# A change to a kernel

A Trainium2 kernel in raw Bass for eight cores. Each change is traced through the code before it is run; then its result is given, and at the end why.

## The inputs

From the reference program:

~~~python
D_MODEL = 1024
BATCH = 8
SEQ = 2048
DEPTH = 4
DEC_BATCH = 128
DEC_SEQ = 8
PAST_LEN = 16384
N_MIXERS = 3
N_A = (DEPTH + 2) // 3
N_B = (DEPTH + 1) // 3
N_C = DEPTH // 3
CONV_W = 3
CHUNK = 128
B_HEADS = 4
B_HEAD_DIM = D_MODEL // B_HEADS
POOL_WINDOWS = (2, 4, 8, 16)
POOL_GROUPS = len(POOL_WINDOWS)
POOL_GROUP_DIM = D_MODEL // POOL_GROUPS
POOL_STATE = max(POOL_WINDOWS) - 1
D_FF = 2816
EPS = 1e-6
def setup_inputs(seed: int = 0) -> dict:
    key = jax.random.key(seed)
    ks = jax.random.split(key, 24)
    nrm = lambda k, shape, s: jax.random.normal(k, shape, jnp.float32) * s
    D = D_MODEL
    return {
        "x_prompt": nrm(ks[0], (BATCH, SEQ, D), 1.0),
        "x_sample": nrm(ks[1], (DEC_BATCH, DEC_SEQ, D), 1.0),
        "state_shortconv": nrm(ks[2], (N_A, DEC_BATCH, CONV_W - 1, D), 1.0),
        "state_pool": nrm(ks[3], (N_C, DEC_BATCH, POOL_STATE, D), 1.0),
        "state_ffnconv": nrm(ks[4], (DEPTH, DEC_BATCH, CONV_W - 1, D_FF), 1.0),
        "g_mix": 1.0 + nrm(ks[5], (DEPTH, D), 0.05),
        "g_ffn": 1.0 + nrm(ks[6], (DEPTH, D), 0.05),
        "g_final": 1.0 + nrm(ks[7], (D,), 0.05),
        "a_w_in": nrm(ks[8], (N_A, D, 3 * D), D ** -0.5),
        "a_conv": nrm(ks[9], (N_A, CONV_W, D), CONV_W ** -0.5),
        "a_w_out": nrm(ks[10], (N_A, D, D), D ** -0.5),
        "b_w_in": nrm(ks[11], (N_B, D, 2 * D), D ** -0.5),
        "b_g_v": 1.0 + nrm(ks[12], (N_B, D), 0.05),
        "b_w_s": nrm(ks[13], (N_B, B_HEADS, CHUNK, CHUNK), CHUNK ** -0.5),
        "b_bias": 1.0 + nrm(ks[14], (N_B, B_HEADS, CHUNK), 0.1),
        "b_w_out": nrm(ks[15], (N_B, D, D), D ** -0.5),
        "c_w_group": nrm(ks[16], (N_C, POOL_GROUPS, POOL_GROUP_DIM, POOL_GROUP_DIM), POOL_GROUP_DIM ** -0.5),
        "c_scale": 1.0 + nrm(ks[17], (N_C, D), 0.1),
        "f_w_up": nrm(ks[18], (DEPTH, D, 2 * D_FF), D ** -0.5),
        "f_conv": nrm(ks[19], (DEPTH, CONV_W, D_FF), CONV_W ** -0.5),
        "f_conv_b": nrm(ks[20], (DEPTH, D_FF), 0.02),
        "f_w_down": nrm(ks[21], (DEPTH, D_FF, D), D_FF ** -0.5),
    }
~~~

## The kernel

This version passes the check below. Parts that the changes do not touch are left out, as marked.

~~~python
from contextlib import ExitStack
import numpy as np
import concourse.bass as bass
import concourse.mybir as mybir
from concourse.bass_utils import run_bass_kernel_spmd
F32 = mybir.dt.float32
BF16 = mybir.dt.bfloat16
ALU = mybir.AluOpType
AF = mybir.ActivationFunctionType
D = 1024
KC = 8
DFF = 2816
MC = 22
DEPTH = 4
EPS = 1e-6
SEQ = 2048
NSEQ = 16
DSEQ = 8
TP = 1024
T0 = TP + NSEQ * DSEQ
NCORES = 8
WIN = (2, 4, 8, 16)
PV_GM = 0
PV_GF = 32
PV_GFIN = 64
PV_AC = 72
PV_CS = 120
PV_FC = 128
PV_FB = 392
PV_N = 480
def _kp(w, cols):
    k = w.shape[0] // 128
    return np.ascontiguousarray(w[:, cols].reshape(k, 128, -1).transpose(1, 0, 2))
LANES = ((0, 512), (512, 512), (1024, 128))
RING = 132
NLOADSEM = 16
def load_plan():
    plan = []
    for i in range(DEPTH):
        kind = i % 3
        if kind == 0:
            plan += [("ain", i, jc, 24) for jc in range(KC)]
            plan += [("out", i, q, 16) for q in range(4)]
        elif kind == 1:
            plan += [("bv", i, h, 32) for h in range(2)]
            plan += [("bu", i, q, 16) for q in range(4)]
            plan += [("out", i, q, 16) for q in range(4)]
        else:
            plan.append(("cg", i, 0, 16))
        plan += [("up", i, m, 16) for m in range(MC)]
        plan += [("dn", i, mo, 22) for mo in range(KC)]
    return plan
def pack_stream(inp):
    parts = []
    for kind, i, x, _ in load_plan():
# ... lines 56 to 73 left out
    return np.concatenate(parts, axis=1)
class Piece:
    __slots__ = ("kind", "key", "eng", "us", "info", "after", "left", "nexts", "rank", "takes", "gives",
                 "signals", "start", "end", "ready", "load", "order", "frees", "late")
    def __init__(self, kind, key, eng, us, rank, info):
        self.kind, self.key, self.eng, self.us, self.rank, self.info = kind, key, eng, us, rank, info
        self.after, self.nexts, self.late = [], [], []
        self.takes = self.gives = self.load = None
        self.signals = ()
        self.frees, self.order = False, None
        self.start = self.end = self.ready = 0.0
class Order:
    def __init__(self):
        self.pieces = []
        self.by = {}
        self.nth = {}
        self.loads = load_plan()
        self.first_load = {(k, i, x): j for j, (k, i, x, _) in enumerate(self.loads)}
    def add(self, kind, key, eng, us, after=(), rank=5, takes=None, gives=None, signals=(), load=None, late=(), **info):
        p = Piece(kind, key, eng, us, rank, info)
        p.takes, p.gives, p.signals, p.load = takes, gives, signals, load
        p.after = [a for a in after if a is not None]
        p.late = list(late)
        self.pieces.append(p)
        self.by[(kind,) + key] = p
        return p
    def lanes(self):
        mm = (0.2158, 0.2158, 0.0558)
        self.tail = [None, None, None]
        self.kept = {}
        for pi in range(2):
            for t in range(3 if pi == 0 else 2):
                self.lane(pi, t, mm[t])
    def pe(self, kind, key, us, t, **kw):
        p = self.add(kind, key, "pe", us, rank=(1, 3, 2)[t], t=t, **kw)
        if self.tail[t] is not None:
            p.after.append(self.tail[t])
        self.tail[t] = p
        return p
    def cost(self, t, wide, narrow):
        return wide if t < 2 else narrow
    def lane(self, pi, t, mm):
        sq = []
        for c in range(KC):
            ld = self.add("xin", (pi, c, t), "sp", self.cost(t, 0.8, 0.25),
                          after=[self.by.get(("yst", pi - 1, c, t))], rank=t, signals=(f"xin{c}_{t}",), pi=pi, c=c, t=t)
            sq.append(ld)
        self.squares(pi, "m0", t, sq)
        for i in range(DEPTH):
            kind = i % 3
            name = f"m{i}"
            if kind == 0:
                h = self.norm(pi, name, t, PV_GM + i * 8, "h")
                inner = self.conv(pi, i, t, "ain", KC, h, mm)
                res = self.outs(pi, i, t, "out", inner, mm, KC)
            elif kind == 1:
                h = self.norm(pi, name, t, PV_GM + i * 8, "h")
                inner = self.spatial(pi, i, t, h, mm)
                res = self.outs(pi, i, t, "out", inner, mm, KC)
            else:
                h = self.norm(pi, name, t, PV_GM + i * 8, "pool")
                res = self.groups(pi, i, t, h, mm)
            self.squares(pi, f"f{i}", t, res)
            h = self.norm(pi, f"f{i}", t, PV_GF + i * 8, "h")
            inner = self.conv(pi, i, t, "up", MC, h, mm)
            res = self.outs(pi, i, t, "dn", inner, mm, MC)
            self.squares(pi, f"m{i + 1}", t, res)
        self.norm(pi, f"m{DEPTH}", t, PV_GFIN, "y")
    def squares(self, pi, name, t, src):
        key = (pi, name, t)
        both = self.by.get(("res", pi, 2, "cg", 7, t)) if name == "f2" else None
        last = None
        for c in range(KC):
            s = self.add("sq", key + (c,), "act", self.cost(t, 0.55, 0.23), after=[src[c]], rank=1 if c == 7 else 4,
                         takes="sq" if 0 < c < 7 else None, signals=("sq",), c=c, t=t, name=name, pi=pi,
                         src=src[c].kind, skey=src[c].key)
            if c == 0:
                last = s
            elif c < 7:
                last = self.add("acc", key + (c,), "dve", self.cost(t, 0.75, 0.35), after=[last, s, both if c == 6 else None],
                                rank=3 if c == 6 else 4, gives=s, signals=("acc",), c=c, t=t, pi=pi, name=name)
        self.add("stat", key, "pe", self.cost(t, 0.43, 0.12), after=[last, s], rank=0, takes="st",
                 signals=("grp",), t=t)
    def norm(self, pi, name, t, goff, where):
        key = (pi, name, t)
        rs = self.add("rsq", key, "act", self.cost(t, 3.9, 3.2), after=[self.by[("stat",) + key]], rank=0,
                      gives=self.by[("stat",) + key], signals=("ln", "rs"), t=t)
        out = []
        before = None
        for c in range(KC):
            if where == "pool":
                hin = self.add("phin", (pi, t, c), "act", 0.2, after=[self.by.get(("phout",) + self.before_lane(pi, t) + (c,))],
                               rank=2, takes="hf", signals=("phin",), pi=pi, t=t, c=c)
                g = c // 2
                us = self.cost(t, 2.9 if g else 2.3, 1.0 + 0.35 * (g + 1))
                p = self.add("pool", (pi, t, c), "dve", us, after=[rs, hin, before], rank=4, signals=("nrm",),
                             key3=key, pi=pi, t=t, c=c, goff=goff)
                self.add("phout", (pi, t, c), "act", 0.2, after=[p], rank=2, gives=hin, signals=("phout",), pi=pi, t=t, c=c)
            else:
                p = self.add("nrm", key + (c,), "dve", self.cost(t, 0.75, 0.35), after=[rs, before],
                             rank=4, signals=("nrm",), where=where, c=c, t=t, goff=goff, pi=pi)
                if where == "y":
                    self.add("yst", (pi, c, t), "sp", 2.0, after=[p], rank=t, signals=(f"yst{c}_{t}",), pi=pi, c=c, t=t)
            before = p
            out.append(p)
        return out
    def before_lane(self, pi, t):
        if t == 2:
            return (None, 2)
        return (pi, 0) if t == 1 else (pi - 1, 1)
    def conv(self, pi, i, t, kind, count, h, mm):
        inner = []
        for m in range(count):
# ... lines 187 to 257 left out
    def outs(self, pi, i, t, kind, inner, mm, nk):
        res = []
        cuts = ((0, 8),) if nk == KC else ((0, 8), (8, 15), (15, 22))
        for mo in range(KC):
# ... lines 262 to 269 left out
                    first = g
                g.info["first"] = first
            g.frees = kind == "dn" or mo % 2 == 1
            res.append(self.add("res", key, "dve", self.cost(t, 0.7, 0.3), after=[g], rank=1 if mo == 7 else 3, gives=first,
                                signals=("res",), t=t, mo=mo, scale=None, grp=first, last=g))
        return res
    def groups(self, pi, i, t, d, mm):
        res = []
        for c in range(KC):
            key = (pi, i, "cg", c, t)
            g = self.pe("cg", key, 2 * mm, after=[d[c | 1]], takes="O", signals=("grp",),
                        load=(pi, self.first_load["cg", i, 0]), t=t, c=c, pi=pi)
            g.frees = c == 7
            res.append(self.add("res", key, "dve", self.cost(t, 0.75, 0.35), after=[g], rank=1 if c == 7 else 3, gives=g,
                                signals=("res",), t=t, mo=c, scale=PV_CS + c, grp=g, last=g))
        return res
    def arrange(self):
        pools = {"E": [0, 1], "L": [2, 3, 4], "O": [5, 6], "st": [7], "gt": [0, 1, 2], "sq": [0, 1], "hf": [0, 1]}
# ... lines 288 to 290 left out
        self.nloads = 2 * npass
# ... lines 292 to 299 left out
                if p.frees:
                    users[p.load] += 1
        self.at_tile, pos = [], 0
        for j in range(self.nloads):
            n = self.loads[j % npass][3]
            if pos + n > RING:
                pos = 0
            self.at_tile.append(pos)
            pos += n
        self.load_after = [None] * self.nloads
        used_up = [None] * self.nloads
        nextload, oldest = 0, 0
        dma_free = 3.0
        engines = {k: 0.0 for k in ("pe", "act", "dve", "sp")}
        waiting = {k: [] for k in engines}
        self.order = {k: [] for k in engines}
        running = []
        now = 0.0
        for p in self.pieces:
            if p.left == 0:
                waiting[p.eng].append(p)
        left = len(self.pieces)
        def shares_room(a, b):
            na, nb = self.loads[a % npass][3], self.loads[b % npass][3]
            return self.at_tile[a] < self.at_tile[b] + nb and self.at_tile[b] < self.at_tile[a] + na
        while left:
# ... lines 326 to 334 left out
            for eng in engines:
                if engines[eng] > now + 1e-9:
                    continue
                best = None
                for p in waiting[eng]:
                    if p.ready > now + 1e-9:
                        continue
# ... lines 342 to 344 left out
                        continue
                    if p.takes is not None and not any(f[0] <= now + 1e-9 for f in free[p.takes]):
                        continue
                    rank = (p.rank, p.ready)
                    if best is None or rank < best[0]:
                        best = (rank, p)
                if best is None:
                    continue
                p = best[1]
                waiting[eng].remove(p)
                if p.takes is not None:
                    f = min(free[p.takes])
                    free[p.takes].remove(f)
                    held[p] = (p.takes, f[1])
                    p.info["place"], p.info["before"] = f[1], f[2]
                p.start, p.end = now, max([now + p.us] + [q.end + 0.3 for q in p.late])
                p.order = len(self.order[eng])
                self.order[eng].append(p)
                engines[eng] = p.end
                running.append(p)
            ahead = [e for e in engines.values() if e > now + 1e-9]
            ahead += [p.end for p in running if p.end > now + 1e-9]
            for eng in engines:
                for p in waiting[eng]:
                    if p.ready > now + 1e-9:
                        ahead.append(p.ready)
                    if p.load is not None and landed[p.load] is not None and landed[p.load] > now + 1e-9:
                        ahead.append(landed[p.load])
                    if p.takes is not None:
                        ahead += [f[0] for f in free[p.takes] if f[0] > now + 1e-9]
            assert ahead, ("stuck", now, left, [(p.kind, p.key) for e in waiting for p in waiting[e]][:12])
            now = min(ahead)
            done = [p for p in running if p.end <= now + 1e-9]
            running = [p for p in running if p.end > now + 1e-9]
            for p in done:
# ... lines 380 to 388 left out
                for q in p.nexts:
                    q.left -= 1
                    q.ready = max(q.ready, p.end + (0.0 if q.eng == p.eng else 0.1))
                    if q.left == 0:
                        waiting[q.eng].append(q)
        self.span = now
        for eng, order in self.order.items():
# ... lines 396 to 400 left out
    def count(self, ev, kind, *key):
        return self.nth[ev, kind, key]
    def of(self, p, ev):
        return self.nth[ev, p.kind, p.key]
def fm(v):
    n = v.shape[-1] // 128
    a = v.reshape(v.shape[:-1] + (n, 128))
    return np.moveaxis(a, -1, 0)
def pack_pvec(inp):
    pv = np.zeros((128, PV_N), np.float32)
    pv[:, PV_GM:PV_GM + 32] = fm(inp["g_mix"]).reshape(128, 32)
    pv[:, PV_GF:PV_GF + 32] = fm(inp["g_ffn"]).reshape(128, 32)
    pv[:, PV_GFIN:PV_GFIN + 8] = fm(inp["g_final"]).reshape(128, 8)
    pv[:, PV_AC:PV_AC + 48] = fm(inp["a_conv"]).reshape(128, 48)
    pv[:, PV_CS:PV_CS + 8] = fm(inp["c_scale"]).reshape(128, 8)
    pv[:, PV_FC:PV_FC + 264] = fm(inp["f_conv"]).reshape(128, 264)
    pv[:, PV_FB:PV_FB + 88] = fm(inp["f_conv_b"]).reshape(128, 88)
    return pv
def pack_pbc(inp):
    pb = np.zeros((128, 2048), np.float32)
    pb[:, 0:1024] = np.broadcast_to(inp["b_g_v"][0][None, :], (128, 1024))
    bias = inp["b_bias"][0]
    pb[:, 1024:1536] = np.broadcast_to(bias.reshape(1, 512), (128, 512))
    bs = np.tile(bias[:, 0:8], (1, 16))
    pb[:, 1536:2048] = np.broadcast_to(bs.reshape(1, 512), (128, 512))
    return pb
FREES = {"vcp": "vcp", "gmul": "gmul", "amul": "mul", "head": "hout", "umul": "mul", "vn": "vn", "sb": "sb",
         "bmul": "mul", "res": "res", "rsq": "ln", "acc": "acc", "phout": "phout"}
class Waits:
    def __init__(self, eng, sems):
        self.eng = eng
        self.sems = sems
        self.seen = {}
    def wait_ge(self, name, value):
        if value > self.seen.get(name, 0):
            self.eng.wait_ge(self.sems[name], value)
            self.seen[name] = value
def build_nc(ncols):
    nc = bass.Bass("TRN2", target_bir_lowering=False)
    def din(name, shape):
        return nc.dram_tensor(name, list(shape), F32, kind="ExternalInput").ap()
    def dout(name, shape):
        return nc.dram_tensor(name, list(shape), F32, kind="ExternalOutput").ap()
# ... lines 444 to 446 left out
    st_f = din("st_f", (128, DEPTH, MC, 34))
    st_p = din("st_p", (128, KC, 255))
    pvec = din("pvec", (128, PV_N))
    pbc = din("pbc", (128, 2048))
# ... lines 451 to 457 left out
    O = Order()
    O.lanes()
    O.arrange()
    of, by = O.of, O.by
    loads = O.loads
    npass = len(loads)
    with ExitStack() as es:
        def sb(name, shape, dt=F32):
            return es.enter_context(nc.sbuf_tensor(name, list(shape), dt))
        X = sb("X", (128, KC, T0))
        H = sb("H", (128, KC, T0), BF16)
        IN = [sb(f"IN{t}", (128, MC * n), BF16) for t, (_, n) in enumerate(LANES)]
        WR = sb("WR", (128, RING * 128), BF16)
        G = [sb(f"G{r}", (128, 514)) for r in range(3)]
        T = [sb(f"T{r}", (128, 512)) for r in range(3)]
        SQ = [sb(f"SQ{r}", (128, 512)) for r in range(2)]
        ACC = sb("ACC", (128, T0))
        RS = sb("RS", (128, T0))
        POOLSC = sb("POOLSC", (128, 1936))
        STA = sb("STA", (128, 2, KC, 34))
        STF = sb("STF", (128, DEPTH, MC, 34))
        STP = sb("STP", (128, KC, 255))
        PV = sb("PV", (128, PV_N))
        PBC = sb("PBC", (128, 1536))
        VNF = sb("VNF", (128, D))
        ONES = sb("ONES", (128, 128), BF16)
        CORR = sb("CORR", (128, 4, 16))
        IOT = sb("IOT", (128, 16))
        WMT = sb("WMT", (128, 4, 128), BF16)
        WMTS = sb("WMTS", (128, 4, 128), BF16)
        SS = sb("SS", (128, 9, 4))
        EPSB = sb("EPSB", (128, 1))
        WIN0 = sb("WIN0", (128, 1))
        JUNK = sb("JUNK", (128, 2, 512), BF16)
        PS = es.enter_context(nc.psum_tensor("PS", [128, 8, 512], F32))
        INNER = [IN[t][:, :].rearrange("p (m t) -> p m t", m=MC) for t in range(3)]
        VN = [IN[t][:, 8 * n:16 * n].rearrange("p (n f) -> p n f", f=D) for t, (_, n) in enumerate(LANES)]
        WMF = IN[1][:, 4096:5120].bitcast(F32).rearrange("p (h t) -> p h t", h=4)
        WMSF = IN[1][:, 5120:6144].bitcast(F32).rearrange("p (h t) -> p h t", h=4)
        HFR = [POOLSC[:, 528 * r:528 * (r + 1)] for r in range(2)]
        HFS = [POOLSC[:, 528 * r + 1:528 * r + 369].rearrange("p (s t) -> p s t", s=NSEQ) for r in range(2)]
        WSUM = POOLSC[:, 1056:1568]
        WSUMS = [POOLSC[:, o:o + 368].rearrange("p (s t) -> p s t", s=NSEQ) for o in (1056, 1568)]
        GVB = PBC[:, 0:1024]
        BB = PBC[:, 1024:1536].rearrange("p (h t) -> p h t", h=4)
# ... lines 503 to 536 left out
        S = {n: es.enter_context(nc.semaphore(f"s_{n}")) for n in names}
        block = es.enter_context(nc.Block())
        def pvc(off):
            return PV[:, off:off + 1]
        def sample(ap):
            return ap.rearrange("p (s t) -> p s t", t=DSEQ)
        def place_free(w, p):
            q = p.info["before"]
            if q is not None:
                w.wait_ge(FREES[q.kind], of(q, FREES[q.kind]))
        def kept_before(w, p, conv):
            d = p.info
            pi, t = O.before_lane(d["pi"], d["t"])
            q = by.get(("hout", pi, d["i"], conv, d["m"], t))
            w.wait_ge("d_sta" if conv == "ain" else "d_stf", 16)
            if q is not None:
                w.wait_ge("hout", of(q, "hout"))
        def chunk_normed(w, pi, name, t, c):
            p = by.get(("nrm", pi, name, t, c))
            w.wait_ge("nrm", of(p, "nrm"))
        def pe_program(e):
            w = Waits(e, S)
            def weights(p, k):
                j = p.load
                w.wait_ge(f"w{j % NLOADSEM}", 16 * (j // NLOADSEM + 1))
                lo = O.at_tile[j] * 128
                return WR[:, lo:lo + loads[j % npass][3] * 128].rearrange("p (k n) -> p k n", k=k)
            for p in O.order["pe"]:
# ... lines 565 to 601 left out
                elif p.kind == "bv":
                    wv = weights(p, KC)
                    c0 = d["nt"] * 128
                    for k in range(KC):
                        chunk_normed(w, d["pi"], "m1", t, k)
                        ins = e.matmul(PS[:, d["place"], :], lhsT=H[:, k, c0:c0 + 128], rhs=wv[:, k, :],
                                       start=k == 0, stop=k == KC - 1)
                    ins.then_inc(S["grp"], 1)
                elif p.kind == "bs":
                    dc = d["dc"]
                    w.wait_ge("const", 5)
                    wm = WMT if t < 2 else WMTS
                    for a, nt in enumerate(d["tiles"]):
                        w.wait_ge("vn", O.count("vn", "vn", d["pi"], nt))
                        ins = e.matmul(PS[:, d["place"], a * 128:(a + 1) * 128], lhsT=VN[t][:, a, dc * 128:(dc + 1) * 128],
                                       rhs=wm[:, dc // 2, :], start=True, stop=True)
                    ins.then_inc(S["grp"], 1)
                elif p.kind == "cg":
                    c = d["c"]
                    g, eh = c // 2, c % 2
                    wv = weights(p, 8)
                    for ch in range(2):
                        w.wait_ge("nrm", O.count("nrm", "pool", d["pi"], t, 2 * g + ch))
                        ins = e.matmul(PS[:, d["place"], 0:n], lhsT=wv[:, 2 * g + ch, eh * 128:(eh + 1) * 128],
                                       rhs=H[:, 2 * g + ch, t0:t0 + n], start=ch == 0, stop=ch == 1)
                    ins.then_inc(S["grp"], 1)
        def act_program(e):
            w = Waits(e, S)
            for p in O.order["act"]:
# ... lines 631 to 634 left out
                    place_free(w, p)
                if p.kind == "sq":
                    c = d["c"]
                    if d["src"] == "xin":
                        w.wait_ge(f"xin{c}_{t}", 16 * (d["pi"] + 1))
                    else:
                        w.wait_ge("res", O.count("res", "res", *d["skey"]))
                    if c == 0:
                        dst = ACC[:, t0:t0 + n]
                    elif c < 7:
                        dst = SQ[d["place"]][:, 0:n]
                    else:
                        dst = H[:, 7, t0:t0 + n]
                    e.activation(out=dst, in_=X[:, c, t0:t0 + n], func=AF.Square).then_inc(S["sq"], 1)
                elif p.kind == "rsq":
                    rs = RS[:, t0:t0 + n]
                    st = by[("stat",) + p.key]
                    w.wait_ge("const", 2)
                    w.wait_ge("grp", of(st, "grp"))
                    e.activation(out=rs, in_=PS[:, st.info["place"], 0:n], func=AF.Ln, bias=EPSB[:, 0:1],
                                 scale=1.0 / D).then_inc(S["ln"], 1)
                    w.wait_ge("ln", of(p, "ln"))
                    e.activation(out=rs, in_=rs, func=AF.Exp, scale=-0.5).then_inc(S["rs"], 1)
                elif p.kind == "head":
                    i, m, g = d["i"], d["m"], d["place"]
# ... lines 660 to 666 left out
                    else:
                        kept = st[:, 2:34].rearrange("p (s t) -> p s t", t=2)
                        gs = G[g][:, 0:160].rearrange("p (s t) -> p s t", t=10)
                        halo, body, src, new = gs[:, :, 0:2], gs[:, :, 2:10], sample(bank), sample(bank)[:, :, 6:8]
                    e.copy(out=halo, in_=kept).then_inc(S["hin"], 1)
                    w.wait_ge("grp", of(grp, "grp"))
                    e.copy(out=body, in_=src)
                    e.activation(out=T[g][:, 0:n], in_=bank, func=AF.Identity, bias=pvc(PV_FB + i * 22 + m),
                                 scale=pvc(PV_FC + i * 66 + 44 + m)).then_inc(S["idn"], 1)
                    w.wait_ge("hin", of(p, "hin"))
                    e.copy(out=kept, in_=new).then_inc(S["hout"], 1)
                elif p.kind == "silu":
                    g = d["slot"].info["place"]
                    w.wait_ge("tap2", O.count("tap2", "taps", *p.key))
                    e.activation(out=T[g][:, 0:n], in_=T[g][:, 0:n], func=AF.Silu).then_inc(S["silu"], 1)
                elif p.kind == "vcp":
                    g = d["place"]
# ... lines 684 to 748 left out
        def dve_program(e):
# ... lines 750 to 758 left out
            def stepped(ins):
                ins.then_inc(S["pstep"], 1)
                nstep[0] += 1
                w.wait_ge("pstep", nstep[0])
            def taps(p, g, w0, w1):
# ... lines 764 to 771 left out
                e.scalar_tensor_tensor(out=ta, in0=g1, scalar=w1, in1=ta, op0=ALU.mult,
                                       op1=ALU.add).then_inc(S["tap1"], 1)
                w.wait_ge("tap1", of(p, "tap1"))
                e.scalar_tensor_tensor(out=ta, in0=g0, scalar=w0, in1=ta, op0=ALU.mult,
                                       op1=ALU.add).then_inc(S["tap2"], 1)
            for p in O.order["dve"]:
# ... lines 778 to 782 left out
                if p.kind == "acc":
                    c = d["c"]
                    s = by[("sq",) + p.key]
                    w.wait_ge("sq", of(s, "sq"))
                    if c == 1:
                        w.wait_ge("sq", O.count("sq", "sq", *p.key[:3], 0))
                    else:
                        w.wait_ge("acc", O.count("acc", "acc", *p.key[:3], c - 1))
                    if c == 6 and d["name"] == "f2":
                        w.wait_ge("grp", O.count("grp", "cg", d["pi"], 2, "cg", 7, t))
                    acc = ACC[:, t0:t0 + n]
                    dst = acc if c < 6 else H[:, 6, t0:t0 + n]
                    e.tensor_tensor(out=dst, in0=acc, in1=SQ[s.info["place"]][:, 0:n], op=ALU.add).then_inc(S["acc"], 1)
                elif p.kind == "nrm":
                    c = d["c"]
                    x = X[:, c, t0:t0 + n]
                    w.wait_ge("rs", O.count("rs", "rsq", *p.key[:3]))
                    dst = H[:, c, t0:t0 + n] if d["where"] == "h" else x
                    e.scalar_tensor_tensor(out=dst, in0=x, scalar=pvc(d["goff"] + c), in1=RS[:, t0:t0 + n],
                                           op0=ALU.mult, op1=ALU.mult).then_inc(S["nrm"], 1)
                elif p.kind == "pool":
                    c = d["c"]
# ... lines 805 to 807 left out
                    x, rs, h = X[:, c, t0:t0 + n], RS[:, t0:t0 + n], H[:, c, t0:t0 + n]
                    w.wait_ge("phin", O.count("phin", "phin", *p.key))
                    w.wait_ge("rs", O.count("rs", "rsq", *d["key3"]))
                    w.wait_ge("corr", 2)
                    if t < 2:
# ... lines 813 to 827 left out
                    else:
# ... lines 829 to 837 left out
                        ins = e.scalar_tensor_tensor(out=sample(h), in0=cur[:, :, 15:23], scalar=1.0 / win,
                                                     in1=hf[:, :, 15:23], op0=ALU.mult, op1=ALU.subtract)
                    ins.then_inc(S["nrm"], 1)
                elif p.kind == "res":
                    x = X[:, d["mo"], t0:t0 + n]
                    bank = PS[:, d["grp"].info["place"], 0:n]
                    w.wait_ge("grp", of(d["last"], "grp"))
                    if d["scale"] is None:
                        ins = e.tensor_tensor(out=x, in0=bank, in1=x, op=ALU.add)
                    else:
                        ins = e.scalar_tensor_tensor(out=x, in0=bank, scalar=pvc(d["scale"]), in1=x,
                                                     op0=ALU.mult, op1=ALU.add)
                    ins.then_inc(S["res"], 1)
                elif p.kind == "gmul":
                    g = d["slot"].info["place"]
                    grp = by[("mm",) + p.key + (1,)]
                    bank = PS[:, grp.info["place"], 0:n]
                    w.wait_ge("grp", of(grp, "grp"))
                    w.wait_ge("vcp", of(d["slot"], "vcp"))
                    if t < 2:
                        ins = e.tensor_tensor(out=G[g][:, 2:514], in0=bank, in1=T[g][:, 0:n], op=ALU.mult)
                    else:
                        ins = e.tensor_tensor(out=G[g][:, 0:160].rearrange("p (s t) -> p s t", t=10)[:, :, 2:10],
                                              in0=sample(bank), in1=sample(T[g][:, 0:n]), op=ALU.mult)
                    ins.then_inc(S["gmul"], 1)
                elif p.kind == "amul":
                    g, m = d["slot"].info["place"], d["m"]
                    grp = by[("mm",) + p.key + (2,)]
                    off = PV_AC + d["i"] // 3 * 24 + m
                    w.wait_ge("idn", O.count("idn", "aid", *p.key))
                    taps(p, g, pvc(off), pvc(off + 8))
                    w.wait_ge("tap2", of(p, "tap2"))
                    w.wait_ge("grp", of(grp, "grp"))
                    e.tensor_tensor(out=INNER[t][:, m, :], in0=PS[:, grp.info["place"], 0:n], in1=T[g][:, 0:n],
                                    op=ALU.mult).then_inc(S["mul"], 1)
                elif p.kind == "taps":
                    off = PV_FC + d["i"] * 66 + d["m"]
                    w.wait_ge("idn", O.count("idn", "head", *p.key))
                    taps(p, d["slot"].info["place"], pvc(off), pvc(off + 22))
                elif p.kind == "umul":
# ... lines 878 to 913 left out
                elif p.kind == "bmul":
                    g, dc = d["slot"].info["place"], d["dc"]
                    grp = by[("mm",) + p.key + (0,)]
                    w.wait_ge("grp", of(grp, "grp"))
                    w.wait_ge("sb", of(d["slot"], "sb"))
                    e.tensor_tensor(out=INNER[t][:, dc, :], in0=PS[:, grp.info["place"], 0:n], in1=T[g][:, 0:n],
                                    op=ALU.mult).then_inc(S["mul"], 1)
        def pool_program(e):
            w = Waits(e, S)
            def load(j):
                a = loads[j % npass][3] * 128
                lo = O.at_tile[j] * 128
                src = sum(x[3] for x in loads[:j % npass]) * 128
                if O.load_after[j] is not None:
                    w.wait_ge("grp", of(O.load_after[j], "grp"))
                e.dma_start(out=WR[:, lo:lo + a].rearrange("p (a b) -> p a b", a=2),
                            in_=wstream[:, src:src + a].rearrange("p (a b) -> p a b", a=2)
                            ).then_inc(S[f"w{j % NLOADSEM}"], 16)
# ... lines 932 to 937 left out
            e.iota(IOT[:, :], [[1, 16]], base=1, channel_multiplier=0,
                   allow_small_or_imprecise_dtypes=True).then_inc(S["const"], 1)
            e.memset(HFR[0][:, 0:1], 0.0)
            e.memset(HFR[1][:, 0:1], 0.0).then_inc(S["const"], 1)
            w.wait_ge("d_wm", 16)
            e.affine_select(out=WMT[:, :, :], in_=WMF[:, :, :], pattern=[[0, 4], [1, 128]], compare_op=ALU.is_ge,
                            fill=0.0, base=0, channel_multiplier=-1)
            w.wait_ge("d_wms", 16 * NSEQ)
            e.affine_select(out=WMTS[:, :, :], in_=WMSF[:, :, :], pattern=[[0, 4], [1, 128]], compare_op=ALU.is_ge,
                            fill=0.0, base=0, channel_multiplier=-1).then_inc(S["const"], 1)
            for j in range(first, O.nloads):
                load(j)
        def sp_program(e):
            w = Waits(e, S)
            e.dma_start(out=PV[:, :], in_=pvec[:, :]).then_inc(S["d_pv"], 16)
            constants = opened = False
            for p in O.order["sp"]:
                d = p.info
                pi, c, t = d["pi"], d["c"], d["t"]
                t0, n = LANES[t]
                if not constants and t > 0:
                    constants = True
                    e.dma_start(out=STA[:, :, :, :], in_=st_a[:, :, :, :]).then_inc(S["d_sta"], 16)
                    e.dma_start(out=WMF, in_=wsT[:, :, :]).then_inc(S["d_wm"], 16)
                    w.wait_ge("blank", 1)
                    for s in range(NSEQ):
                        e.dma_start(out=WMSF[8 * s:8 * s + 8, :, 8 * s:8 * s + 8],
                                    in_=wsT[0:8, :, 0:8]).then_inc(S["d_wms"], 16)
                    e.dma_start(out=STF[:, :, :, :], in_=st_f[:, :, :, :]).then_inc(S["d_stf"], 16)
                    e.dma_start(out=PBC[:, :], in_=pbc[:, 0:1536]).then_inc(S["d_pbc"], 16)
                    e.dma_start(out=STP[:, :, :], in_=st_p[:, :, :]).then_inc(S["d_stp"], 16)
                if p.kind == "xin":
                    if pi > 0:
                        w.wait_ge(f"yst{c}_{t}", 16 * pi)
                    src = xT[:, c, pi * TP + t0:pi * TP + t0 + n] if t < 2 else xsT[:, c, :]
                    e.dma_start(out=X[:, c, t0:t0 + n], in_=src).then_inc(S[f"xin{c}_{t}"], 16)
                else:
                    if not opened:
                        opened = True
                        w.wait_ge("vn", O.count("vn", "vn", 0, 8))
                        e.dma_start(out=o_cv[:, :], in_=VNF[:, :]).then_inc(S["d_cv"], 16)
                    col = pi * TP + t0 if t < 2 else SEQ
                    w.wait_ge("nrm", O.count("nrm", "nrm", pi, f"m{DEPTH}", t, c))
                    e.dma_start(out=yT[:, c, col:col + n], in_=X[:, c, t0:t0 + n]).then_inc(S[f"yst{c}_{t}"], 16)
            w.wait_ge("hout", max(v for (ev, _, _), v in O.nth.items() if ev == "hout"))
            w.wait_ge("phout", max(v for (ev, _, _), v in O.nth.items() if ev == "phout"))
            e.dma_start(out=o_a[:, :, :, :], in_=STA[:, :, :, :]).then_inc(S["d_oa"], 16)
            e.dma_start(out=o_f[:, :, :, :], in_=STF[:, :, :, :]).then_inc(S["d_of"], 16)
            e.dma_start(out=o_p[:, :, :], in_=STP[:, :, :]).then_inc(S["d_op"], 16)
            for name in ("d_cv", "d_oa", "d_of", "d_op"):
                w.wait_ge(name, 16)
            for c in range(KC):
                for t in range(3):
                    w.wait_ge(f"yst{c}_{t}", 32 if t < 2 else 16)
        block.tensor(pe_program)
        block.scalar(act_program)
# ... lines 994 to 997 left out
_NC_CACHE = {}
def kernel(**inp):
# ... lines 1000 to 1002 left out
    pbc = pack_pbc(inp)
# ... lines 1004 to 1025 left out
    res = run_bass_kernel_spmd(nc, in_maps, core_ids=list(range(NCORES)))
    B = NCORES
# ... lines 1028 to 1036 left out
    def unfm(a):
        a = np.moveaxis(a, 0, -1)
        a = np.swapaxes(a, -3, -2)
        return a.reshape(a.shape[:-2] + (-1,))
# ... lines 1041 to 1048 left out
        of = unfm(r["o_f"])
# ... lines 1050 to 1057 left out
~~~

## The check

Each version is built for the chip and then run in the instruction-level simulator with its race detector on. The run must end, and the outputs must be finite and agree with the reference within bounds. A version can fail by a data race, a semaphore race, a deadlock, NaN or inf, wrong values, a read of memory that it has not written, or a refusal by the build. The simulator fills memory that was never written with NaN and refuses most reads of bytes that still belong to an earlier tile.

## Change 1, to the kernel above

~~~diff
--- before.py
+++ after.py
@@ -34,6 +34,7 @@
 LANES = ((0, 512), (512, 512), (1024, 128))
 RING = 132
 NLOADSEM = 16
+SPASS = 0
 def load_plan():
     plan = []
     for i in range(DEPTH):
@@ -74,13 +75,13 @@
     return np.concatenate(parts, axis=1)
 class Piece:
     __slots__ = ("kind", "key", "eng", "us", "info", "after", "left", "nexts", "rank", "takes", "gives",
-                 "signals", "start", "end", "ready", "load", "order", "frees", "late")
+                 "signals", "start", "end", "ready", "load", "order", "frees", "late", "lands")
     def __init__(self, kind, key, eng, us, rank, info):
         self.kind, self.key, self.eng, self.us, self.rank, self.info = kind, key, eng, us, rank, info
         self.after, self.nexts, self.late = [], [], []
         self.takes = self.gives = self.load = None
         self.signals = ()
-        self.frees, self.order = False, None
+        self.frees, self.order, self.lands = False, None, 0.0
         self.start = self.end = self.ready = 0.0
 class Order:
     def __init__(self):
@@ -89,11 +90,12 @@
         self.nth = {}
         self.loads = load_plan()
         self.first_load = {(k, i, x): j for j, (k, i, x, _) in enumerate(self.loads)}
-    def add(self, kind, key, eng, us, after=(), rank=5, takes=None, gives=None, signals=(), load=None, late=(), **info):
+    def add(self, kind, key, eng, us, after=(), rank=5, takes=None, gives=None, signals=(), load=None, late=(), lands=0.0, **info):
         p = Piece(kind, key, eng, us, rank, info)
         p.takes, p.gives, p.signals, p.load = takes, gives, signals, load
         p.after = [a for a in after if a is not None]
         p.late = list(late)
+        p.lands = lands
         self.pieces.append(p)
         self.by[(kind,) + key] = p
         return p
@@ -102,7 +104,7 @@
         self.tail = [None, None, None]
         self.kept = {}
         for pi in range(2):
-            for t in range(3 if pi == 0 else 2):
+            for t in range(3 if pi == SPASS else 2):
                 self.lane(pi, t, mm[t])
     def pe(self, kind, key, us, t, **kw):
         p = self.add(kind, key, "pe", us, rank=(1, 3, 2)[t], t=t, **kw)
@@ -115,8 +117,10 @@
     def lane(self, pi, t, mm):
         sq = []
         for c in range(KC):
-            ld = self.add("xin", (pi, c, t), "sp", self.cost(t, 0.8, 0.25),
-                          after=[self.by.get(("yst", pi - 1, c, t))], rank=t, signals=(f"xin{c}_{t}",), pi=pi, c=c, t=t)
+            last = self.by.get(("ogrp", 0, DEPTH - 1, "dn", KC - 1, t, 15)) if pi else None
+            kept = [self.by["phout", 0, u, KC - 1] for u in range(3) if ("phout", 0, u, KC - 1) in self.by] if pi and c == 7 else []
+            ld = self.add("xin", (pi, c, t), "sp", 0.45, lands=self.cost(t, 4.0, 2.5), after=[last] + kept, rank=t,
+                          signals=(f"xin{c}_{t}",), pi=pi, c=c, t=t, last=last, kept=kept)
             sq.append(ld)
         self.squares(pi, "m0", t, sq)
         for i in range(DEPTH):
@@ -162,7 +166,7 @@
         before = None
         for c in range(KC):
             if where == "pool":
-                hin = self.add("phin", (pi, t, c), "act", 0.2, after=[self.by.get(("phout",) + self.before_lane(pi, t) + (c,))],
+                hin = self.add("phin", (pi, t, c), "act", 0.2, after=[self.by["stat", pi, name, t], self.by.get(("phout",) + self.before_lane(pi, t) + (c,))],
                                rank=2, takes="hf", signals=("phin",), pi=pi, t=t, c=c)
                 g = c // 2
                 us = self.cost(t, 2.9 if g else 2.3, 1.0 + 0.35 * (g + 1))
@@ -173,7 +177,7 @@
                 p = self.add("nrm", key + (c,), "dve", self.cost(t, 0.75, 0.35), after=[rs, before],
                              rank=4, signals=("nrm",), where=where, c=c, t=t, goff=goff, pi=pi)
                 if where == "y":
-                    self.add("yst", (pi, c, t), "sp", 2.0, after=[p], rank=t, signals=(f"yst{c}_{t}",), pi=pi, c=c, t=t)
+                    self.add("yst", (pi, c, t), "sp", 0.45, lands=4.0, after=[p], rank=t, signals=(f"yst{c}_{t}",), pi=pi, c=c, t=t)
             before = p
             out.append(p)
         return out
@@ -270,8 +274,9 @@
                     first = g
                 g.info["first"] = first
             g.frees = kind == "dn" or mo % 2 == 1
-            res.append(self.add("res", key, "dve", self.cost(t, 0.7, 0.3), after=[g], rank=1 if mo == 7 else 3, gives=first,
-                                signals=("res",), t=t, mo=mo, scale=None, grp=first, last=g))
+            res.append(self.add("res", key, "dve", self.cost(t, 0.7, 0.3),
+                                after=[g, self.by.get(("yst", 0, mo, t)) if pi and i == 0 else None], rank=1 if mo == 7 else 3, gives=first,
+                                signals=("res",), t=t, mo=mo, scale=None, grp=first, last=g, pi=pi, i=i))
         return res
     def groups(self, pi, i, t, d, mm):
         res = []
@@ -281,7 +286,7 @@
                         load=(pi, self.first_load["cg", i, 0]), t=t, c=c, pi=pi)
             g.frees = c == 7
             res.append(self.add("res", key, "dve", self.cost(t, 0.75, 0.35), after=[g], rank=1 if c == 7 else 3, gives=g,
-                                signals=("res",), t=t, mo=c, scale=PV_CS + c, grp=g, last=g))
+                                signals=("res",), t=t, mo=c, scale=PV_CS + c, grp=g, last=g, pi=pi, i=i))
         return res
     def arrange(self):
         pools = {"E": [0, 1], "L": [2, 3, 4], "O": [5, 6], "st": [7], "gt": [0, 1, 2], "sq": [0, 1], "hf": [0, 1]}
@@ -357,10 +362,10 @@
                     free[p.takes].remove(f)
                     held[p] = (p.takes, f[1])
                     p.info["place"], p.info["before"] = f[1], f[2]
-                p.start, p.end = now, max([now + p.us] + [q.end + 0.3 for q in p.late])
+                p.start, p.end = now, max([now + p.us + p.lands] + [q.end + 0.3 for q in p.late])
                 p.order = len(self.order[eng])
                 self.order[eng].append(p)
-                engines[eng] = p.end
+                engines[eng] = p.end - p.lands
                 running.append(p)
             ahead = [e for e in engines.values() if e > now + 1e-9]
             ahead += [p.end for p in running if p.end > now + 1e-9]
@@ -540,6 +545,13 @@
             return PV[:, off:off + 1]
         def sample(ap):
             return ap.rearrange("p (s t) -> p s t", t=DSEQ)
+        def rows_in(pi, t, c):
+            t0, n = LANES[t]
+            if pi == 0 or t == 2:
+                return X[:, c, t0:t0 + n]
+            if c == 7:
+                return HFR[t][:, 16:528]
+            return IN[t][:, (8 + 2 * c) * n:(10 + 2 * c) * n].bitcast(F32)
         def place_free(w, p):
             q = p.info["before"]
             if q is not None:
@@ -635,8 +647,10 @@
                     place_free(w, p)
                 if p.kind == "sq":
                     c = d["c"]
+                    src = X[:, c, t0:t0 + n]
                     if d["src"] == "xin":
-                        w.wait_ge(f"xin{c}_{t}", 16 * (d["pi"] + 1))
+                        src = rows_in(d["pi"], t, c)
+                        w.wait_ge(f"xin{c}_{t}", 16 * d["pi"] + 16 if t < 2 else 16)
                     else:
                         w.wait_ge("res", O.count("res", "res", *d["skey"]))
                     if c == 0:
@@ -645,7 +659,7 @@
                         dst = SQ[d["place"]][:, 0:n]
                     else:
                         dst = H[:, 7, t0:t0 + n]
-                    e.activation(out=dst, in_=X[:, c, t0:t0 + n], func=AF.Square).then_inc(S["sq"], 1)
+                    e.activation(out=dst, in_=src, func=AF.Square).then_inc(S["sq"], 1)
                 elif p.kind == "rsq":
                     rs = RS[:, t0:t0 + n]
                     st = by[("stat",) + p.key]
@@ -798,6 +812,8 @@
                     x = X[:, c, t0:t0 + n]
                     w.wait_ge("rs", O.count("rs", "rsq", *p.key[:3]))
                     dst = H[:, c, t0:t0 + n] if d["where"] == "h" else x
+                    if p.key[1] == "m0":
+                        x = rows_in(d["pi"], t, c)
                     e.scalar_tensor_tensor(out=dst, in0=x, scalar=pvc(d["goff"] + c), in1=RS[:, t0:t0 + n],
                                            op0=ALU.mult, op1=ALU.mult).then_inc(S["nrm"], 1)
                 elif p.kind == "pool":
@@ -843,7 +859,10 @@
                     bank = PS[:, d["grp"].info["place"], 0:n]
                     w.wait_ge("grp", of(d["last"], "grp"))
                     if d["scale"] is None:
-                        ins = e.tensor_tensor(out=x, in0=bank, in1=x, op=ALU.add)
+                        old = rows_in(d["pi"], t, d["mo"]) if p.key[1:3] == (0, "out") else x
+                        if d["pi"] and t < 2:
+                            w.wait_ge(f"yst{d['mo']}_{t}", 16)
+                        ins = e.tensor_tensor(out=x, in0=bank, in1=old, op=ALU.add)
                     else:
                         ins = e.scalar_tensor_tensor(out=x, in0=bank, scalar=pvc(d["scale"]), in1=x,
                                                      op0=ALU.mult, op1=ALU.add)
@@ -939,42 +958,47 @@
                    allow_small_or_imprecise_dtypes=True).then_inc(S["const"], 1)
             e.memset(HFR[0][:, 0:1], 0.0)
             e.memset(HFR[1][:, 0:1], 0.0).then_inc(S["const"], 1)
+            for j in range(first, first + 12):
+                load(j)
             w.wait_ge("d_wm", 16)
             e.affine_select(out=WMT[:, :, :], in_=WMF[:, :, :], pattern=[[0, 4], [1, 128]], compare_op=ALU.is_ge,
                             fill=0.0, base=0, channel_multiplier=-1)
             w.wait_ge("d_wms", 16 * NSEQ)
             e.affine_select(out=WMTS[:, :, :], in_=WMSF[:, :, :], pattern=[[0, 4], [1, 128]], compare_op=ALU.is_ge,
                             fill=0.0, base=0, channel_multiplier=-1).then_inc(S["const"], 1)
-            for j in range(first, O.nloads):
+            for j in range(first + 12, O.nloads):
                 load(j)
         def sp_program(e):
             w = Waits(e, S)
             e.dma_start(out=PV[:, :], in_=pvec[:, :]).then_inc(S["d_pv"], 16)
-            constants = opened = False
+            seen = opened = False
             for p in O.order["sp"]:
                 d = p.info
                 pi, c, t = d["pi"], d["c"], d["t"]
                 t0, n = LANES[t]
-                if not constants and t > 0:
-                    constants = True
+                if t == 1 and not seen:
+                    seen = True
                     e.dma_start(out=STA[:, :, :, :], in_=st_a[:, :, :, :]).then_inc(S["d_sta"], 16)
+                if not opened and (pi > 0 or p.kind == "yst" or (t == 2 and c == 7)):
+                    opened = True
+                    e.dma_start(out=STF[:, :, :, :], in_=st_f[:, :, :, :]).then_inc(S["d_stf"], 16)
+                    e.dma_start(out=PBC[:, :], in_=pbc[:, 0:1536]).then_inc(S["d_pbc"], 16)
                     e.dma_start(out=WMF, in_=wsT[:, :, :]).then_inc(S["d_wm"], 16)
+                    e.dma_start(out=STP[:, :, :], in_=st_p[:, :, :]).then_inc(S["d_stp"], 16)
                     w.wait_ge("blank", 1)
                     for s in range(NSEQ):
                         e.dma_start(out=WMSF[8 * s:8 * s + 8, :, 8 * s:8 * s + 8],
                                     in_=wsT[0:8, :, 0:8]).then_inc(S["d_wms"], 16)
-                    e.dma_start(out=STF[:, :, :, :], in_=st_f[:, :, :, :]).then_inc(S["d_stf"], 16)
-                    e.dma_start(out=PBC[:, :], in_=pbc[:, 0:1536]).then_inc(S["d_pbc"], 16)
-                    e.dma_start(out=STP[:, :, :], in_=st_p[:, :, :]).then_inc(S["d_stp"], 16)
                 if p.kind == "xin":
-                    if pi > 0:
-                        w.wait_ge(f"yst{c}_{t}", 16 * pi)
+                    if pi > 0 and t < 2:
+                        w.wait_ge("grp", of(d["last"], "grp"))
+                        for q in d["kept"]:
+                            w.wait_ge("phout", of(q, "phout"))
                     src = xT[:, c, pi * TP + t0:pi * TP + t0 + n] if t < 2 else xsT[:, c, :]
-                    e.dma_start(out=X[:, c, t0:t0 + n], in_=src).then_inc(S[f"xin{c}_{t}"], 16)
+                    e.dma_start(out=rows_in(pi, t, c), in_=src).then_inc(S[f"xin{c}_{t}"], 16)
                 else:
-                    if not opened:
-                        opened = True
-                        w.wait_ge("vn", O.count("vn", "vn", 0, 8))
+                    if t == 2 and c == 0:
+                        w.wait_ge("vn", O.count("vn", "vn", SPASS, 8))
                         e.dma_start(out=o_cv[:, :], in_=VNF[:, :]).then_inc(S["d_cv"], 16)
                     col = pi * TP + t0 if t < 2 else SEQ
                     w.wait_ge("nrm", O.count("nrm", "nrm", pi, f"m{DEPTH}", t, c))
~~~

### Trace

1. The diff, in order.
- `SPASS = 0`: the sample lane stays in pass 0.
- `Piece.lands`: DMA landing time, used only by the planner. The engine frees at `p.end - p.lands`.
- `xin` of pass 1: now depends on the last `dn` group of the lane, plus three `phout` for c 7, instead of on `yst`.
- `phin`: a further planning edge from `stat`. `yst`: new planner costs.
- `res`: depends on `yst` in pass 1 layer 0 and carries `pi`, `i`.
- `rows_in`: pass 1 rows go to `IN[t]` (c 0..6) and to `HFR[t]` (c 7).
- `sq`, `nrm` of m0 and `res` of layer 0 read `rows_in`. `res` waits on `yst`.
- Pool program: 12 loads moved before the `affine_select`s.
- SP program: constants reordered, `xin` waits replaced, `o_cv` moved to lane 2's first `yst`.

2. Shapes of `rows_in`. For t<2, n=512, c=0 takes bf16 columns 4096..5120 and c=6 takes 10240..11264, which is the end of `MC * n` = 11264. The bitcast gives 512 fp32, with 4-byte alignment. `HFR[t][:,16:528]` is POOLSC 16..528 or 544..1056, 512 fp32, ending where `WSUM` starts. All legal and in bounds.

3. Who holds `IN[t]` when the DMA writes? Its pass 0 readers on PE end with `dn` mo 7, cut starting at 15. `w.wait_ge("grp", of(d["last"], "grp"))` covers them, since lane groups are chained by `tail` and the Trainium skill says matmuls complete in program order. The exact `ogrp` key is built in lines left out of `outs`; the cuts `(15,22)` fit it. In pass 1, `ain` fills INNER m 0..7 (columns 0..4095), disjoint from the rows. `umul` m≥8 follows the f0 norm, which follows all eight `res` reads. Closed.

4. `HFR` with c 7: SP waits for `phout` (0,u,7), u=0,1,2, and within a lane phout 6 is ready before phout 7 at equal rank. In pass 1 lane 0's pool could take slot 1, where lane 1's row 7 lies. Is lane 1 past layer 0 by then? Between layer 0's `out` and `cg` lie 352+176+64+64+64 and more ring tiles against `RING = 132`. Each load waits for the last user of its room, so lane 1's layer 0 groups, and hence its `res`, precede. `phin` writes only the halo for t<2. Closed.

5. X and `yst`. `res` in pass 1 overwrites X[mo] only after `w.wait_ge(f"yst{d['mo']}_{t}", 16)`. Pass 1's `yst` raises it to 32 only after that. `xin` reaches 32 after the ACT wait for 16 has long passed. The planner has the matching `yst` edge for i==0, so this adds no cycle.

6. SP and Pool order. Pass 0 `xin` run by rank: t=0 c 0..7, t=1, t=2. STA goes out at the first t=1, the rest before t=2 c=7. The Pool queue issues loads first..first+11 before waiting on `d_wm`. `first` is left out; five ain loads of 24 fill 120 of 132, so about 5, giving loads 5..16. Load 16 is up m=4; these need only layer 0 groups, and in the printed lines `const` 5 is first needed by `bs` in layer 1. WMF and WMSF occupy INNER m 8..11 of lane 1; up m=8 is load 20, after the selects in Pool order. Any guard in `umul` is left out. No deadlock shows.

7. What else did the removed `w.wait_ge(f"yst{c}_{t}", 16 * pi)` order? `yst` came after nrm m4, which came after rsq m4, stat m4 and acc m4. Pass 1's `xin` now depends only on the last `dn` group (plus three `phout` for c 7), which comes before that `stat`, `rsq` and `nrm`. So the lane's m0 squares of pass 1 can overlap the m4 norm of pass 0. Shared by both: `ACC[:, t0:t0+n]`, `H[:,6]`, `H[:,7]`, `RS[:, t0:t0+n]`.

8. ACC and H first. With time 0 at the end of the last `dn` group, m4 runs res 0.7, sq 0.55, stat 0.43, so rsq m4 is ready near 2.1. The first `xin` lands near 0.45+4.0=4.5. rsq has rank 0, so ACT likely queues it before sq (1,m0,0). Its wait on stat's `grp` then orders acc c 6 and the reads of H before ACT's new writes. Nothing requires this, though; the planned times favour it.

9. RS. Readers: nrm m4 c 0..7 on DVE, `in1=RS[:, t0:t0 + n]`. Next writer: rsq (1,m0,t), `e.activation(out=rs, ...)`, whose printed waits are `const` 2 and `grp` of stat (1,m0,t). Its `after` is that stat alone. That stat follows acc c 6 and sq c 7 of pass 1. Neither depends on nrm m4. DVE order could help, if nrm m4 c 7 stands before acc (1,m0,6).

10. Timing by the planner. rsq m4 ends near 6.1, nrm c 0 runs 6.2 to 6.95, and eight nrm alone need 6.0, to about 12.2. sq (1,m0) c 0 and c 1 follow on ACT after 6.1, so acc c 1 is ready near 7.3. nrm and acc c 1..5 both have rank 4 and are picked by `ready`, so they alternate: n0 n1 a1 n2 a2 n3 a3 n4 a4 n5 a5. acc c 6 has rank 3, so it goes before n6 and n7. Its partner sq c 7 has rank 1; its row lands near 8*0.45+4.0=7.6, which is earlier. Stat then takes 0.43 at rank 0, and rsq starts with rank 0 while n6 and n7, 1.5 of DVE time, may still run.

11. Could another wait order n7 before that rsq? ACT's printed wait list has none on nrm of m4. PE has no consumer of nrm m4. A `place_free` wait on `res` of another lane could do so by chance only if that `res` stood after n7 in DVE order. Another lane's backlog on ACT could also push acc c 6 past n7, but nothing in the code enforces it. In earlier norms the protection was real: the next squares came from `res`, behind matmuls that waited for nrm. For m4 the path was `yst`, and it is gone.

12. Weighing. The row buffers, `HFR`, X and the semaphores hold. RS is left without an ordering from the last norm's reads in pass 0 to the first rsq of pass 1, for lanes 0 and 1, and the planned order probably puts the write beside the reads. ACC is exposed more weakly. The likely first report is a data race on RS. Wrong y values would follow from the same overlap, but the detector would meet the race first. The doubt is whether the unseen ranks and backlog happen to place every nrm m4 before acc c 6.

Verdict before the run: it fails with a data race (chance of passing: 24 in 100).

### Result

The version failed with a data race.

~~~text
RaceCondition: Single-core race (core 0)
WRITE(H) without proper synchronization with prior op READ(H) which is PE instruction #8576, but this WRITE is only synchronized with PE instructions through #8574.
Prior Instruction I-9935 :  PE Matmult out=[dt.float32@PS_set+3584:[[4096, 128], [1, 512]]] in=[dt.bfloat16@H_set+8576:[[9216, 128], [1, 512]], dt.bfloat16@ONES_set:[[128, 128], [1, 128]]] start_tensor_calc=False stop_tensor_calc=True tile_size=(128, 128) tile_position=(0, 0)  update:S[s_grp]++1
Current Instruction I-20350 : ACT Activation out=[dt.bfloat16@H_set+8576:[[9216, 128], [1, 512]]] in=[dt.float32@POOLSC_set+544:[[1936, 128], [1, 512]], 0, 1, 0] func=ActivationFunctionType.Square  update:S[s_sq]++1
~~~

## Trying a fix

Step 7 found it. `H_set+8576` is chunk 7 of lane 1 (7*1152+512), PE #8576 the final m4 stat matmul, I-20350 the pass 1 square of `HFR[1]`. Lacking the removed `yst` path, ACT's squares need `nrm` m4 c 7; that also protects ACC, H[:,6] and RS.

~~~diff
--- before.py
+++ after.py
@@ -147,7 +147,8 @@
         key = (pi, name, t)
         both = self.by.get(("res", pi, 2, "cg", 7, t)) if name == "f2" else None
+        final = self.by["nrm", 0, f"m{DEPTH}", t, KC - 1] if pi and name == "m0" else None
         last = None
         for c in range(KC):
-            s = self.add("sq", key + (c,), "act", self.cost(t, 0.55, 0.23), after=[src[c]], rank=1 if c == 7 else 4,
+            s = self.add("sq", key + (c,), "act", self.cost(t, 0.55, 0.23), after=[src[c], final], rank=1 if c == 7 else 4,
                          takes="sq" if 0 < c < 7 else None, signals=("sq",), c=c, t=t, name=name, pi=pi,
                          src=src[c].kind, skey=src[c].key)
@@ -651,4 +652,6 @@
                     if d["src"] == "xin":
                         src = rows_in(d["pi"], t, c)
+                        if d["pi"]:
+                            w.wait_ge("nrm", O.count("nrm", "nrm", 0, f"m{DEPTH}", t, KC - 1))
                         w.wait_ge(f"xin{c}_{t}", 16 * d["pi"] + 16 if t < 2 else 16)
                     else:
~~~

The last `nrm` of m4 follows rsq, stat and acc of m4, so its count orders all old uses of ACC, H and RS before the new squares. The planner gets the same edge for all eight squares, so none holds an SQ slot ahead of it and no cycle is added. Loads stay early. The replanned order could still expose a hidden fault in the row buffers or `HFR`; that risk is smaller than the likely pass. Chance of passing: 80 in 100.

The patched version passed the check.

The run confirms that the final-norm wait removes the reported race. It tests neither ACC nor RS alone, and the patched version was not run on a chip. The patch cures the fault but adds more order than needed. "ACT's squares need `nrm` m4 c 7" is false: they need the m4 `stat`, and only `rsq` (1,m0,t) needs that `nrm`. The squares could wait for the `stat` alone, and that `rsq` for the `nrm`. The squares lose their overlap with the final norms; the early loads stay.

## Why change 1 failed

The rule is the Trainium skill's overview: engines run in parallel and only semaphores order them. Before the change, `xin` waited for `yst`, which follows `nrm`, `rsq` and the `stat` of `m4`. The new `grp` wait on the last `dn` group stops short of that `stat`. A chip would be exposed too, as the square may overwrite `H` before `stat` reads it (not run).

The trace in hindsight. The forecast was right, but the trace ranked the wrong buffer first. Step 7 decided it: the removed `yst` wait was the path that mattered.

Step 8 is false for lane 1 in "the planned times favour it". It says itself that nothing requires the order. The square of c 7 has rank 1 and no edge to c 0, and the message shows lane 1's ahead of the `rsq` that waits for the `stat`. The 2.1 estimate ignored other lanes.

Step 12 is false in "The likely first report is a data race on RS": the report is on `H`. No run reported the RS race of steps 9 to 11. The patched version closes it too, since the new `rsq` follows squares that wait for the last `nrm` of `m4`.

Steps 3, 4, 6, 8 and 10 rested on left-out lines or estimated times.

To carry over. When a load is redirected to a new buffer and its old wait is dropped, list every scratch buffer that wait ordered indirectly (here `H`, `ACC`, `RS`), and check that waits still in the code, with program order on one engine, put its old uses before its new writes. A planned time does not.
